# A change to a kernel

A Trainium2 kernel in raw Bass. Each change is traced through the code before it is run; then its result is given, and at the end why.

## The inputs

From the reference program:

~~~python
D_MODEL = 1024
BATCH = 1
SEQ = 2048
DEPTH = 1
N_MIXERS = 2
N_LRU = (DEPTH + N_MIXERS - 1) // N_MIXERS
N_SSD = DEPTH // N_MIXERS
CONV_W = 4
EPS = 1e-6
LRU_WIDTH = D_MODEL
LRU_HEADS = 8
LRU_BLOCK = LRU_WIDTH // LRU_HEADS
LRU_C = 8.0
SSD_D_INNER = 2 * D_MODEL
SSD_HEAD_DIM = 64
SSD_HEADS = SSD_D_INNER // SSD_HEAD_DIM
SSD_GROUPS = 4
SSD_HPG = SSD_HEADS // SSD_GROUPS
SSD_STATE = 128
SSD_CHUNK = 128
SSD_CONV_DIM = SSD_D_INNER + 2 * SSD_GROUPS * SSD_STATE
SSD_IN_DIM = SSD_D_INNER + SSD_CONV_DIM + SSD_HEADS
N_EXPERTS = 16
N_EXPERT_GROUPS = 4
EXPERTS_PER_GROUP = N_EXPERTS // N_EXPERT_GROUPS
TOP_K = 2
D_EXPERT = D_MODEL // 4
kernel_name = "hybrid_rglru_ssd_grouped_moe_adaln"
~~~

The reference program's inputs, by name, type and shape:

~~~text
x: float32 [1, 2048, 1024]
c: float32 [1, 1024]
ada_w: float32 [1, 1024, 6144]
ada_b: float32 [1, 6144]
norm1_g: float32 [1, 1024]
norm2_g: float32 [1, 1024]
lru_w_in: float32 [1, 1024, 2048]
lru_conv_w: float32 [1, 4, 1024]
lru_conv_b: float32 [1, 1024]
lru_wa: float32 [1, 8, 128, 128]
lru_ba: float32 [1, 1024]
lru_wx: float32 [1, 8, 128, 128]
lru_bx: float32 [1, 1024]
lru_lambda: float32 [1, 1024]
lru_w_out: float32 [1, 1024, 1024]
ssd_w_in: float32 [0, 1024, 5152]
ssd_conv_w: float32 [0, 4, 3072]
ssd_conv_b: float32 [0, 3072]
ssd_dt_bias: float32 [0, 32]
ssd_a_log: float32 [0, 32]
ssd_d: float32 [0, 32]
ssd_norm_g: float32 [0, 2048]
ssd_w_out: float32 [0, 2048, 1024]
router_w: float32 [1024, 16]
router_b: float32 [16]
moe_w_gate: float32 [1, 16, 1024, 256]
moe_w_up: float32 [1, 16, 1024, 256]
moe_w_down: float32 [1, 16, 256, 1024]
final_norm_g: float32 [1024]
~~~

## The kernel

This version passes the check below. Parts that the changes do not touch are left out, as marked.

~~~python
import concourse.bass as bass
from concourse import mybir
from contextlib import ExitStack
F32 = mybir.dt.float32
F32R = mybir.dt.float32r
I32 = mybir.dt.int32
ALU = mybir.AluOpType
ACT = mybir.ActivationFunctionType
AX = mybir.AxisListType
ds = bass.ds
P = 128
D = 1024
S = 2048
KD = D // P
NT = S // P
NB = 512
EPS = 1e-6
LRU_C = 8.0
CONV = 4
VROWS = 4 + CONV + 3
HALF = S // 2
E = 16
# ... lines 23 to 25 left out
TOPK = 2
MAXB = S * TOPK // P + E
LEAD = 3
WE = KD * 2 * FE + FE // P * D
SLOTS = E * S
LESS = 3
SKIP = 1 << 17
RING = 8
def at_least(it, k):
    return not isinstance(it, int) or it >= k
# ... lines 36 to 49 left out
def norm_and_lru(nc, sem, cst, io, cond, y_dram, mod_dram, slots):
    ctx = ExitStack()
    with ctx:
        at32 = lambda: -(-nc.sbuf_base // 32) * 32
        def sb(n, s, d=F32):
            at[n] = at32()
            return ctx.enter_context(nc.sbuf_tensor(n, s, d))
        at = {}
        over = lambda n, s, base, skip=0: nc.alloc_sbuf_tensor_at(n, s, F32, offset=at[base] + 4 * skip)
# ... lines 59 to 65 stand in the diff
        gw = sb("gate_w", [P, 2, P])
        gwh, gwl = sb("gate_w_hi", [P, 2, P], F32R), sb("gate_w_lo", [P, 2, P], F32R)
        vec, dec = sb("v_cols", [P, VROWS, KD]), sb("decay", [P, 2, KD])
# ... lines 69 to 74 stand in the diff
        zero = sb("zero3", [P, CONV - 1])
        XB, TR, TI, A, T, M, GE = [sb(n, [P, HALF]) for n in ("XB", "TR", "TI", "A", "T", "M", "GE")]
        XBh, XBl = sb("XBh", [P, NB], F32R), sb("XBl", [P, NB], F32R)
        carry = sb("carry", [P, 1])
# ... lines 79 to 86 stand in the diff
        px = [ps("px0", [P, NB]), ps("px1", [P, NB])]
        pg = [ps("pg0", [P, NB]), ps("pg1", [P, NB])]
# ... lines 89 to 94 stand in the diff
        x_in = [sem(f"x_in{u}") for u in range(len(XT))]
# ... lines 96 to 102 stand in the diff
        gw_in = sem("gw_in")
        s_a, s_b = sem("sp_a"), sem("sp_b")
        gw_hi_done, gw_lo_done, xbh_done, xbl_done = [sem(n) for n in ("gw_hi_done", "gw_lo_done", "xbh_done", "xbl_done")]
        x_mm, g_mm, gate_mm = sem("x_mm"), sem("g_mm"), sem("gate_mm")
        xu_ready, halo_ready, tap0, tap1, tap2, conv = [sem(n) for n in
                                                       ("xu_ready", "halo_ready", "tap0", "tap1", "tap2", "conv")]
        tr_ready, ti_ready, a_ready, sq_ready, m_ready = [sem(n) for n in
                                                          ("tr_ready", "ti_ready", "a_ready", "sq_ready", "m_ready")]
        root_ready, ix_ready, b_ready, scan_ready, carried, gelu, y_ready, y_out = [sem(n) for n in
                          ("root_ready", "ix_ready", "b_ready", "scan_ready", "carried", "gelu", "y_ready", "y_out")]
# ... lines 113 to 119 left out
        NH = HALF // NB
# ... lines 121 to 128 left out
        def _(sp):
            def load_gate(j):
                sp.nop(nofuse=True)
                sp.dma_start(raw["g"][:], w_v[:, :, ds(j * P, P)]).then_inc(raw_in["g"], 16)
            def load_gw(j):
                sp.nop(nofuse=True)
                sp.dma_start(gw[:, 0], io["lru_wa"][0, ds(j, 1)].rearrange("o i q -> (o i) q")).then_inc(gw_in, 16)
                sp.dma_start(gw[:, 1], io["lru_wx"][0, ds(j, 1)].rearrange("o i q -> (o i) q")).then_inc(gw_in, 16)
            def store_y(j, h):
                sp.wait_ge(y_ready, 2 * j + h + 1)
                sp.nop(nofuse=True)
                sp.dma_start(y_v[:, ds(j, 1), h * TH:(h + 1) * TH, :].rearrange("p o t n -> p (o t) n"),
                             M[:].rearrange("p (t n) -> p t n", n=P)).then_inc(y_out, 16)
            def fill_pads(j):
                sp.nop(nofuse=True)
                for i in range(E // KD):
                    for t in slots:
                        sp.dma_start(t[ds(j * (E // KD * S) + i * S, P), :], io["x"][0, 0:P, :]).then_inc(pad_filled, 16)
            def body(j, last):
                if not last:
                    sp.wait_ge(lo_done["x"], j + 1)
                    sp.dma_start(raw["x"][:], w_v[:, :, ds(j * P + (D + P), P)]).then_inc(raw_in["x"], 16)
# ... lines 151 to 154 left out
                if at_least(j, 1):
# ... lines 156 to 160 left out
            assert KD == 4 * D // NB
            def load_bias(m):
                sp.nop(nofuse=True)
                sp.dma_start(mrow[:], io["ada_b"][0:1, ds(m * NB + 2 * D, NB)]).then_inc(bias_in, 16)
            def store_mod(m):
                sp.wait_ge(mrow_ready, m + 1)
                sp.nop(nofuse=True)
                sp.dma_start(mod_dram[0:1, ds(m * NB, NB)], mrow[:]).then_inc(mo, 16)
                sp.wait_ge(mo, m * 16 + 16)
            def load_tile(it):
                if it >= XR:
# ... lines 172 to 178 stand in the diff
                     (io["norm1_g"][0], KD)]
            r0 = 0
# ... lines 181 to 193 stand in the diff
            store_mod(KD - 1)
            sp.wait_ge(y_out, 16 * 2 * KD)
            sp.wait_ge(pad_filled, 16 * 2 * E)
        @block.scalar
        def _(act):
            ada_v = io["ada_w"][0].rearrange("(p k) n -> p k n", k=KD)
            for q in range(KD // 2):
                act.dma_start(ada[:, 2 * q:2 * q + 2], ada_v[:, 2 * q:2 * q + 2, 0:2 * D]).then_inc(ada_in[q], 16)
# ... lines 202 to 208 stand in the diff
                act.wait_ge(ssq_ready, it)
                nc.scalar.activation(junk[:], xt[it % XR][:], ACT.Square, accum_out=ssq[:, it:it + 1]).then_inc(ssq_ready, 1)
# ... lines 211 to 265 stand in the diff
                nc.scalar.activation(TR[:, n * NB:(n + 1) * NB], pr[:], ACT.Tanh, scale=0.5,
                                     bias=gb[:, 0, ds(j, 1)]).then_inc(tr_ready, 1)
                act.nop(nofuse=True)
                nc.scalar.activation(TI[:, n * NB:(n + 1) * NB], pi[:], ACT.Tanh, scale=0.5,
                                     bias=gb[:, 1, ds(j, 1)]).then_inc(ti_ready, 1)
            def decay(hh, j, first):
                act.wait_ge(tr_ready, (hh + 1) * NH)
                if not first:
                    act.wait_ge(scan_ready, hh)
                act.nop(nofuse=True)
                nc.scalar.activation(T[:], TR[:], ACT.Tanh, scale=dec[:, 0, ds(j, 1)], bias=dec[:, 0, ds(j, 1)])
                act.nop(nofuse=True)
                nc.scalar.activation(A[:], TR[:], ACT.Exp, scale=dec[:, 1, ds(j, 1)], bias=dec[:, 1, ds(j, 1)])\
                    .then_inc(a_ready, 1)
                act.wait_ge(a_ready, hh + 1)
# ... lines 281 to 292 stand in the diff
            def branch(j, hh, n, begins, ends):
                c = hh * NH + n
# ... lines 295 to 301 stand in the diff
                    act.wait_ge(ix_ready, hh)
                act.nop(nofuse=True)
                nc.scalar.activation(XB[:, n * NB:(n + 1) * NB], xu[:, n, 0:NB], ACT.Identity,
                                     scale=cw[:, 0, ds(j, 1)], bias=cb[:, ds(j, 1)]).then_inc(tap0, 1)
            def halo(c, n, ends_channel):
                if not (isinstance(c, int) and c == 0):
                    act.wait_ge(conv, c)
                tail = zero[:] if ends_channel else xu[:, n, NB:]
                nc.scalar.activation(xu[:, 1 - n, 0:CONV - 1], tail, ACT.Copy).then_inc(halo_ready, 1)
            def high_xb(c, n):
# ... lines 312 to 314 left out
                nc.scalar.activation(XBh[:], XB[:, n * NB:(n + 1) * NB], ACT.Copy).then_inc(xbh_done, 1)
            def body(j, last):
                begins = not at_least(j, 1)
                for h in range(2):
                    hh = 2 * j + h
                    c = hh * NH
                    before = not (begins and h == 0)
                    jp = j if h == 1 else j - 1
                    if h == 0 and not begins:
                        act.wait_ge(g_mm, 4 * j)
                        convert("g", j)
                    if before:
                        gates_out(c - 1, 1, jp)
                    if h == 0 and not begins:
                        act.wait_ge(gw_in, 32 * (j + 1))
                        act.wait_ge(gate_mm, 4 * j)
# ... lines 331 to 344 stand in the diff
                    branch(j, hh, 1, begins, last)
# ... lines 346 to 354 stand in the diff
                        act.wait_ge(s_b, 13)
                    if before:
# ... lines 357 to 369 stand in the diff
        def _(dve):
            nc.vector.memset(zero[:], 0.0).then_inc(cond_ready, 1)
            dve.wait_ge(cth_ready, 1)
# ... lines 373 to 376 left out
            def weigh(k):
                if k % 2 == 0:
                    dve.wait_ge(ada_in[k // 2], 16)
                dve.wait_ge(acc_step, k)
                if k == 0:
                    nc.vector.tensor_scalar(acc[:], ada[:, 0], cond[:, 0:1], None, ALU.mult).then_inc(acc_step, 1)
                else:
                    nc.vector.scalar_tensor_tensor(acc[:], ada[:, k], cond[:, k:k + 1], acc[:], ALU.mult, ALU.add)\
                        .then_inc(acc_step, 1)
            def diagonal(it):
                dve.wait_ge(std_ready, it + 1)
                nc.vector.reciprocal(rstd[:, it:it + 1], std[:, it:it + 1]).then_inc(diag_ready, 1)
                dve.wait_ge(diag_ready, 2 * it + 1)
                if it >= NDIAG:
                    dve.wait_ge(turned, it - NDIAG + 1)
                if it < FIRST_SCALED:
                    nc.vector.tensor_scalar(diag[:, it % NDIAG], cst["ident"][:], rstd[:, it:it + 1], None, ALU.mult)\
                        .then_inc(diag_ready, 1)
                else:
                    nc.vector.tensor_scalar(xt[it % XR][:], xt[it % XR][:], rstd[:, it:it + 1], None, ALU.mult)\
                        .then_inc(diag_ready, 1)
            def columns():
                dve.wait_ge(rows_and_sums, 2)
                nc.vector.tensor_tensor(vec[:, 8:10], pg[1][:, 0:2 * KD].rearrange("p (a k) -> p a k", k=KD), vec[:, 8:10],
                                        ALU.add).then_inc(vec_ready, 1)
# ... lines 402 to 420 stand in the diff
            def low_gates(j):
                dve.wait_ge(gw_hi_done, j + 1)
                nc.vector.tensor_tensor(gwl[:], gw[:], gwh[:].bitcast(F32), ALU.subtract).then_inc(gw_lo_done, 1)
            weigh(0)
# ... lines 425 to 460 stand in the diff
            nc.vector.tensor_tensor(sp_t[:, 4], sp_t[:, 4], sp_t[:, 5], ALU.add).then_inc(s_b, 1)
            dve.wait_ge(s_b, 5)
            nc.vector.tensor_tensor(sp_t[:, 3], sp_t[:, 3], sp_t[:, 1], ALU.mult).then_inc(s_b, 1)
            nc.vector.reciprocal(sp_t[:, 5], sp_t[:, 4]).then_inc(s_b, 1)
# ... lines 465 to 476 stand in the diff
                nc.vector.tensor_tensor(M[:], M[:], GE[:], ALU.mult).then_inc(y_ready, 1)
            def mod_row(m):
                dve.wait_ge(msum, m + 1)
# ... lines 480 to 492 left out
            def scan(hh, starts, first):
                dve.wait_ge(b_ready, hh + 1)
                if not first:
# ... lines 496 to 500 left out
            def taps(j, c, n):
                xb = XB[:, n * NB:(n + 1) * NB]
                dve.wait_ge(tap0, c + 1)
                for w, before, done in ((1, None, tap1), (2, tap1, tap2), (3, tap2, conv)):
                    if before is not None:
                        dve.wait_ge(before, c + 1)
                    nc.vector.scalar_tensor_tensor(xb, xu[:, n, w:w + NB], cw[:, w, ds(j, 1)], xb,
                                                   ALU.mult, ALU.add).then_inc(done, 1)
            def low_xb(c, n):
# ... lines 510 to 512 left out
                nc.vector.tensor_tensor(XBl[:], XB[:, n * NB:(n + 1) * NB], XBh[:].bitcast(F32), ALU.subtract).then_inc(xbl_done, 1)
            def body(j, last):
                begins = not at_least(j, 1)
                for h in range(2):
                    hh = 2 * j + h
                    c = hh * NH
                    before = not (begins and h == 0)
                    if h == 0 and not begins:
                        low_weights("g", j)
                    if before:
                        gated_input(hh - 1)
                    if h == 0 and not begins:
                        low_gates(j)
                    if before:
                        root_arg(hh - 1)
# ... lines 528 to 551 stand in the diff
            scan_input(2 * KD - 1)
            scan(2 * KD - 1, False, False)
            finish(2 * KD)
        @block.gpsimd
        def _(pool):
            ada_v = io["ada_w"][0].rearrange("(p k) n -> p k n", k=KD)
            KH = KD // 4
            NM = 4 * D // NB
            def load(m, q):
# ... lines 561 to 570 stand in the diff
                    if k % KH == 0:
                        pool.wait_ge(stg_in[q % 2], m * 32 + 16 * (q // 2 + 1))
                    if k == 0:
                        if at_least(m, 1):
                            pool.wait_ge(msum, m)
                        pool.nop(nofuse=True)
                        nc.gpsimd.tensor_scalar(macc[:], stg[:, q % 2, k % KH], cond[:, k:k + 1], 0.0, ALU.mult, ALU.add).then_inc(ma, 1)
                        continue
                    pool.wait_ge(ma, m * KD + k)
                    pool.nop(nofuse=True)
                    nc.gpsimd.tensor_scalar(mtmp[:], stg[:, q % 2, k % KH], cond[:, k:k + 1], 0.0, ALU.mult, ALU.add).then_inc(mt, 1)
                    pool.wait_ge(mt, m * (KD - 1) + k)
                    nc.gpsimd.tensor_tensor(macc[:], macc[:], mtmp[:], ALU.add).then_inc(ma, 1)
                    if k % KH == KH - 1:
# ... lines 585 to 587 left out
                        elif not last:
# ... lines 589 to 593 left out
        @block.tensor
        def _(pe):
# ... lines 596 to 602 stand in the diff
                        last = nc.tensor.matmul(dst, rows, diag[:, it % NDIAG], start=True, stop=True)
                    else:
                        last = nc.tensor.transpose(dst, rows, cst["ident"][:])
# ... lines 606 to 624 stand in the diff
                return last
            def body(j, last):
                def gates(h, n):
                    c = (2 * j + h) * NH + n
                    if h == 0 and n == 0:
                        pe.wait_ge(gw_lo_done, j + 1)
                    pe.wait_ge(xbl_done, c + 1)
# ... lines 632 to 638 stand in the diff
                        last_mm = nc.tensor.matmul(dst[:], gwl[:, g], XBh[:], start=False, stop=True)
                    last_mm.then_inc(gate_mm, 1)
                def mod_sum():
                    pe.wait_ge(ma, KD * j + KD)
                    if at_least(j, 1):
                        pe.wait_ge(mrow_ready, j)
                    nc.tensor.matmul(pmod[:], cst["ones"][:], macc[:], start=True, stop=True).then_inc(msum, 1)
                for h in range(2):
# ... lines 647 to 671 stand in the diff
DOWN = KD * 2 * FE
NQ = 4
# ... lines 674 to 677 left out
def load_quarter(sp, io, w, raws, i, q):
    raw, arrived = raws[q][:], w["in"][q]
    src = lambda t: io[t][0, expert_at(i)].rearrange("(k p) f -> p k f", p=P)
    if q == NQ - 1:
        sp.dma_start(raw.rearrange("p (k n) -> p k n", n=D), src("moe_w_down")).then_inc(arrived, 16)
    else:
        ks = slice(QAT[q] // (2 * FE), QAT[q + 1] // (2 * FE))
        dst = raw.rearrange("p (k a f) -> p k a f", a=2, f=FE)
        sp.dma_start(dst[:, :, 0], src("moe_w_gate")[:, ks]).then_inc(arrived, 16)
        sp.dma_start(dst[:, :, 1], src("moe_w_up")[:, ks]).then_inc(arrived, 16)
def out_and_route(nc, ctx, sem, cst, io, dr, tab, w, g2row):
    if True:
        sb = lambda n, s, d=F32: ctx.enter_context(nc.sbuf_tensor(n, s, d))
        ps = lambda n, s: ctx.enter_context(nc.psum_tensor(n, s, F32))
# ... lines 692 to 696 left out
        w["over"] = lambda name, shape, slot, d=F32, skip=0: nc.alloc_sbuf_tensor_at(name, shape, d, offset=at + 4 * (slot * D + skip))
# ... lines 698 to 700 left out
        ssq, var, root0, part, rstd = [sb(n, [P, 2]) for n in ("b_ssq", "b_var", "b_root0", "b_part", "b_rstd")]
# ... lines 702 to 707 left out
        GT = 2
# ... lines 709 to 713 left out
        posf, later = sb("posf", [P, TOPK, GT]), sb("later", [P, TOPK, GT])
# ... lines 715 to 723 left out
        first, sole, second, flag = [sb(n, [P, MAXB]) for n in ("d_first", "d_sole", "d_second", "d_flag")]
# ... lines 725 to 727 left out
        pt = ps("b_pt", [P, D])
# ... lines 729 to 732 left out
        w.update(nhalf=nhalf, consts=consts, CONSTS=CONSTS)
# ... lines 734 to 740 left out
        w.update(sent=sent, sent_x=sent_x, tabled=tabled)
        yhi, ylo, mm, gated, resid = sem("b_yhi"), sem("b_ylo"), sem("b_mm"), sem("b_gated"), sem("b_resid")
        sqd, root_step, rooted, scaled, shifted = sem("b_sq"), sem("b_root_step"), sem("b_rooted"), sem("b_scaled"), sem("b_shifted")
        turned, hT_ready, routed, logit = sem("b_turned"), sem("b_hT_s"), sem("b_routed"), sem("b_logit")
# ... lines 745 to 790 left out
        def out_scalar(act):
            def high(it):
                u = it % 2
                act.wait_ge(y_in[u], it // 2 * 16 + 16)
                if it >= 2:
                    act.wait_ge(mm, it - 1)
                nc.scalar.activation(yh[u][:], yt[:, u], ACT.Copy).then_inc(yhi, 1)
            def squares(it):
                act.wait_ge(resid, it + 1)
                if it >= 2:
                    act.wait_ge(rooted, it - 1)
                nc.scalar.activation(gy[:], x2[:, it % RING], ACT.Square, scale=1.0 / 32,
                                     accum_out=ssq[:, it % 2:it % 2 + 1]).then_inc(sqd, 1)
            def evacuate(it):
                act.wait_ge(turned, it + 1)
                if it >= 1:
                    act.wait_ge(routed, it)
                else:
                    act.wait_ge(cols_ready, 5)
                nc.scalar.activation(hT[:], pt[:], ACT.Copy).then_inc(hT_ready, 1)
# ... lines 811 to 813 left out
            def high_w(q):
                act.wait_ge(w["in"][q], 16 * QLOADS[q])
                dst = w["hi"][:, QAT[q]:QAT[q + 1]] if q < NQ - 1 else w["dn"][:, 0:WE - DOWN]
                nc.scalar.activation(dst, w["raw"][q][:], ACT.Copy).then_inc(w["hi_done"], 1)
            high(0)
            for k in range(KD):
                act.wait_ge(wr_in[k // 2], 32)
                nc.scalar.activation(wo_hi[:, k], wr[:, k], ACT.Copy).then_inc(wo_h, 1)
# ... lines 822 to 838 left out
        def out_vector(dve):
# ... lines 840 to 845 left out
            def low(it):
                u = it % 2
                dve.wait_ge(yhi, it + 1)
                if it >= 2:
                    dve.wait_ge(mm, it - 1)
                v.tensor_tensor(yl[u][:], yt[:, u], yh[u][:].bitcast(F32), ALU.subtract).then_inc(ylo, 1)
# ... lines 852 to 867 left out
            def scale(it):
# ... lines 869 to 880 left out
            def softmax_in(g):
                done(v.tensor_reduce(mx[:], lg[:], AX.X, ALU.max))
                v.tensor_tensor(work[:], lg[:], wide(mx[:], E), ALU.subtract).then_inc(exp_in, 1)
# ... lines 884 to 932 left out
            for k in range(KD):
                dve.wait_ge(wo_h, k + 1)
                v.tensor_tensor(wo_lo[:, k], wr[:, k], wo_hi[:, k].bitcast(F32), ALU.subtract).then_inc(wo_l, 1)
# ... lines 936 to 940 left out
            v.tensor_reduce(shw[:], rwm[:].rearrange("p k e -> p e k"), AX.X, ALU.add).then_inc(cols_ready, 1)
# ... lines 942 to 947 left out
            def low_w(q):
                dve.wait_ge(w["hi_done"], q + 1)
                wcols = slice(QAT[q], QAT[q + 1])
                v.tensor_tensor(w["lo"][:, wcols], w["raw"][q][:], w["hi"][:, wcols].bitcast(F32),
                                ALU.subtract).then_inc(w["lo_done"][q % 2], 1)
# ... lines 953 to 1018 left out
            v.scalar_tensor_tensor(tab["convert"][:], sole[:], 128.0, eb[:], ALU.mult, ALU.add).then_inc(tabled, 1)
            dve.wait_ge(tabled, 1)
        def out_gpsimd(pool):
# ... lines 1022 to 1060 left out
            def shift(it):
# ... lines 1062 to 1101 left out
        def out_tensor(pe):
            def main(it, half, ks):
                u = it % 2
                for k in ks:
                    for h in (range(2) if half is None else (half,)):
                        tok, hcols = slice(k * P, (k + 1) * P), slice(h * NB, (h + 1) * NB)
# ... lines 1108 to 1111 left out
                        last = nc.tensor.matmul(po[u][:, hcols], yl[u][:, tok], wo_hi[:, k, hcols], start=False, stop=(k == KD - 1))
                return last
            def turn(it):
                pe.wait_ge(resid, it + 1)
                if it >= 1:
                    pe.wait_ge(hT_ready, it)
                for k in range(KD):
                    last = nc.tensor.transpose(pt[:, k * P:(k + 1) * P], x2[:, it % RING, k * P:(k + 1) * P], cst["ident"][:])
                last.then_inc(turned, 1)
            def route(it):
# ... lines 1122 to 1124 left out
                for k in range(KD):
                    last = nc.tensor.matmul(pl[:, 0:E], hT[:, k * P:(k + 1) * P], rwm[:, k], start=(k == 0), stop=(k == KD - 1))
# ... lines 1127 to 1131 left out
                nc.tensor.matmul(prank[:, 1, 0:GT * E], cst["ones"][:], m2d, start=True, stop=True).then_inc(ranked, 1)
# ... lines 1133 to 1136 left out
            nc.tensor.matmul(prank[:, 0, 0:E], cst["ones"][:], shw[:], start=True, stop=True).then_inc(shw_sum, 1)
# ... lines 1138 to 1155 left out
def experts(nc, ctx, sem, cst, io, tab, w, dr, g2row, out):
    if True:
        sb = lambda n, s, d=F32: ctx.enter_context(nc.sbuf_tensor(n, s, d))
        over = w["over"]
# ... lines 1160 to 1165 left out
        squares = over("e_sq", [P, D + 1], 9)
# ... lines 1167 to 1174 left out
        ssq, root0, part, rstd = [sb(n, [P, 1]) for n in ("e_ssq", "e_root0", "e_part", "e_rstd")]
# ... lines 1176 to 1183 left out
        gathered, turned, xh_ready, xl_ready = sem("gathered"), sem("e_turned"), sem("xh_ready"), sem("xl_ready")
        gu_mm, th_ready, tmp_ready, av_ready = sem("gu_mm"), sem("th_ready"), sem("tmp_ready"), sem("av_ready")
        av_turned, ah_ready = sem("av_turned"), sem("ah_ready")
        d_mm, y_ready = sem("d_mm"), sem("ey_ready")
        KF = FE // P
# ... lines 1189 to 1217 left out
        def low_w(dve, word):
            dues, e, off, before = word
# ... lines 1220 to 1226 left out
        def expert_gpsimd(pool):
# ... lines 1228 to 1244 left out
            def weigh(b, first=False):
                if first:
                    pool.wait_ge(fg_in, 16)
                else:
                    pool.wait_ge(out_done, b * 16)
                pool.wait_ge(acc_ready, b + 1)
                pool.nop(nofuse=True)
                nc.gpsimd.tensor_copy(idx_o[:], recs[:, ds(b, 1), 1]).then_inc(idx_o_ready, 1)
                pool.wait_ge(scaled_row, b + 1)
                nc.gpsimd.tensor_tensor(ob[:], obs[:], fg[:], ALU.mult).then_inc(out_ready, 1)
# ... lines 1255 to 1295 left out
        def expert_scalar(act):
# ... lines 1297 to 1341 left out
            def high_w(b, first=False):
                dues, e, off, before = convert_word(act, b)
# ... lines 1344 to 1417 left out
        def expert_vector(dve):
# ... lines 1419 to 1454 left out
            low = lambda b: low_w(dve, convert_word(dve, b))
# ... lines 1456 to 1491 left out
        def expert_tensor(pe):
            def turn(b):
                if isinstance(b, int) and b < LEAD:
                    pe.wait_ge(gathered, (b + 1) * 16)
                else:
                    pe.wait_ge(gathered, b * 32 + (32 - 16 * LEAD))
                for k in range(KD):
                    last = nc.tensor.transpose(tp[:, k * P:(k + 1) * P], xg[:, k * P:(k + 1) * P], cst["ident"][:])
                last.then_inc(turned, 1)
# ... lines 1501 to 1505 left out
            def gate_up(b, first=False, turn_before=False):
# ... lines 1507 to 1509 left out
                for k in range(KD):
# ... lines 1511 to 1515 left out
                    tok = slice(k * P, (k + 1) * P)
# ... lines 1517 to 1521 left out
                    last = nc.tensor.matmul(gu[:], xl[:, tok], hi, start=False, stop=(k == KD - 1))
# ... lines 1523 to 1559 left out
def build(nc, io, out):
    ctx = ExitStack()
    with ctx:
        sb = lambda n, s, d=F32: ctx.enter_context(nc.sbuf_tensor(n, s, d))
        sem = lambda n: ctx.enter_context(nc.semaphore(n))
        cst = {"ident": sb("ident", [P, P]), "ones": sb("ones", [P, P]), "eps": sb("eps", [P, 1])}
# ... lines 1566 to 1568 left out
        dr = {"y": y_dram, "mod": mod_dram,
              "rec": nc.dram_tensor("rec_scratch", (SLOTS, 4), I32, kind="Internal").ap(),
              "h": nc.dram_tensor("hn2_slots", (SLOTS, D), F32, kind="Internal").ap(),
              "x2": nc.dram_tensor("x2_slots", (SLOTS, D), F32, kind="Internal").ap()}
# ... lines 1573 to 1589 left out
        w = {"raw": [sb(f"w_raw{q}", [P, QAT[q + 1] - QAT[q]]) for q in range(2)], "in": [sem(f"raw_in{q}") for q in range(NQ)],
             "hi_done": sem("w_hi_done"), "lo_done": [sem("w_lo_done0"), sem("w_lo_done1")]}
# ... lines 1592 to 1644 left out
~~~

## The check

Each version is built for the chip and then run in the instruction-level simulator with its race detector on. The run must end, and the outputs must be finite and agree with the reference within bounds. A version can fail by a data race, a semaphore race, a deadlock, NaN or inf, wrong values, a read of memory that it has not written, or a refusal by the build. The simulator fills memory that was never written with NaN and refuses most reads of bytes that still belong to an earlier tile. The race detector takes semaphore waits and drains, with what follows from them, as order. Queue order serves between TensorE's matmuls and transposes, except in the row-tile case below; on another engine it does not order a compute instruction's write after an earlier compute instruction's read, whatever the distance. It also counts as data races, when nothing orders them, two engines on one PSUM bank and 32-partition quadrant, reads included; two matmuls from different row tiles of one tiling mode into one bank and quadrant; and two Pool instructions in which different Q7 cores both read or both write the same 16 partitions, the cores being counted from each operand's start partition. A wait on an engine's compute instruction covers its earlier compute instructions. Most reads of SBUF or PSUM bytes last written under another tensor's name are refused, padding included.

## Change 1, to the kernel above

~~~diff
--- before.py
+++ after.py
@@ -59,7 +59,6 @@
         ps = lambda n, s: ctx.enter_context(nc.psum_tensor(n, s, F32))
         hT_hi, hT_lo = sb("hT_hi", [P, KD, S], F32R), sb("hT_lo", [P, KD, S], F32R)
         ada = over("n_ada", [P, KD, 2 * D], "hT_hi")
-        zT = over("n_zT", [P, KD, S], "hT_lo")
         raw = {"x": sb("raw_x", [P, KD, P]), "g": sb("raw_g", [P, KD, P])}
         whi = {"x": sb("wx_hi", [P, KD, P], F32R), "g": sb("wg_hi", [P, KD, P], F32R)}
         wlo = {"x": sb("wx_lo", [P, KD, P], F32R), "g": sb("wg_lo", [P, KD, P], F32R)}
@@ -69,6 +68,7 @@
         lam, cb, gb, cw = vec[:, 0], vec[:, 1], vec[:, 2:4], vec[:, 4:4 + CONV]
         shift, scale, norm_g = vec[:, 8], vec[:, 9], vec[:, 10]
         sp_t = sb("sp_t", [P, 6, KD])
+        bias, part = sb("in_bias", [P, 2, KD]), sb("bias_part", [P, P])
         ct, cth = sb("n_c", [P, KD]), sb("n_cth", [P, KD])
         ssq, std, rstd = [sb(n, [P, NT]) for n in ("n_ssq", "n_std", "n_rstd")]
         xu = sb("xu", [P, 2, CONV - 1 + NB])
@@ -79,8 +79,9 @@
         stg = sb("stg", [P, 2, KD // 4, NB])
         mtmp = sb("mtmp", [P, NB])
         macc = sb("macc", [P, NB])
+        shifted = {True: over("w_shifted0", [P, KD, P], "stg"), False: over("w_shifted", [P, KD, P], "GE")}
         XT = ("A", "T", "M", "GE", "TI")
-        XR, NDIAG, FIRST_SCALED = len(XT), 4, 5
+        XR, NDIAG, FIRST_SCALED = len(XT), 4, 4
         acc = over("n_acc", [P, 2 * D], "stg")
         vrow, diag = over("v_rows", [VROWS * KD, P], "mtmp"), over("n_diag", [P, NDIAG, P], "macc")
         xt = [over("n_x_" + n, [P, D], n) for n in XT]
@@ -89,6 +90,7 @@
         pt = [ps("n_pt0", [P, D]), ps("n_pt1", [P, D])]
         pr, pi = pt[0][:, 0:NB], pt[0][:, NB:]
         pmod, junk = pt[1][:, 0:NB], TR
+        pbias = {True: pg[1][:, 4 * KD:4 * KD + 2], False: pt[1][:, NB:NB + 2]}
         mrow = sb("mod_row", [1, NB])
         raw_in = {"x": sem("raw_x_in"), "g": sem("raw_g_in")}
         c_in, rows_in, ada_in = sem("c_in"), sem("rows_in"), [sem(f"ada_in{k}") for k in range(KD // 2)]
@@ -96,7 +98,7 @@
         cth_ready, cond_ready, acc_step = sem("cth_ready"), sem("cond_ready"), sem("acc_step")
         rows_and_sums, vec_ready = sem("rows_and_sums"), sem("vec_ready")
         ssq_ready, std_ready, diag_ready = [sem(n) for n in ("ssq_ready", "std_ready", "diag_ready")]
-        turned, zT_ready, v_dve, v_act = sem("turned"), sem("zT_ready"), sem("v_dve"), sem("v_act")
+        turned, prepared, bias_mm, bias_ready = sem("turned"), sem("w_prepared"), sem("bias_mm"), sem("bias_ready")
         hi_ready, lo_ready = sem("hi_ready"), sem("lo_ready")
         hi_done = {"x": sem("wx_hi_done"), "g": sem("wg_hi_done")}
         lo_done = {"x": sem("wx_lo_done"), "g": sem("wg_lo_done")}
@@ -172,7 +174,6 @@
                     sp.wait_ge(turned, it - XR + 1)
                 sp.dma_start(xt[it % XR][:], io["x"][0, it * P:(it + 1) * P, :]).then_inc(x_in[it % XR], 16)
             sp.dma_start(ct[:], io["c"][0].rearrange("(p k) -> p k", k=KD)).then_inc(c_in, 16)
-            load_tile(0)
             by_row = lambda a: a.rearrange("(r n) -> r n", n=P)
             rows = [(io[n][0], KD) for n in ("lru_lambda", "lru_conv_b", "lru_ba", "lru_bx")]
             rows += [(io["lru_conv_w"][0].rearrange("w d -> (w d)"), CONV * KD), (io["ada_b"][0, 0:2 * D], 2 * KD),
@@ -181,13 +182,12 @@
             for src, n in rows:
                 sp.dma_start(vrow[r0:r0 + n, :], by_row(src)).then_inc(rows_in, 16)
                 r0 += n
-            for it in range(1, XR):
-                load_tile(it)
             sp.dma_start(raw["x"][:], w_v[:, :, D:D + P]).then_inc(raw_in["x"], 16)
             load_gate(0)
             load_gw(0)
             load_bias(0)
-            for it in range(XR, NT):
+            sp.wait_ge(ada_in[2], 16)
+            for it in range(NT):
                 load_tile(it)
             channels(sp, body)
             store_y(KD - 1, 1)
@@ -202,7 +202,7 @@
             act.wait_ge(c_in, 16)
             nc.scalar.activation(cth[:], ct[:], ACT.Tanh, scale=0.5).then_inc(cth_ready, 1)
             def convert(br, j):
-                act.wait_ge(raw_in[br], 16 * (j + 1))
+                act.wait_ge(prepared, 6 * j + (2 if br == "x" else 5))
                 nc.scalar.activation(whi[br][:], raw[br][:], ACT.Copy).then_inc(hi_done[br], 1)
             def squares(it):
                 act.wait_ge(x_in[it % XR], it // XR * 16 + 16)
@@ -211,55 +211,49 @@
                 act.wait_ge(ssq_ready, it + 1)
                 nc.scalar.activation(std[:, it:it + 1], ssq[:, it:it + 1], ACT.Sqrt, scale=1.0 / D,
                                      bias=cst["eps"][:]).then_inc(std_ready, 1)
-            def evacuate(it):
+            def high(it):
+                if it == 0:
+                    act.wait_ge(acc_step, KD)
                 act.wait_ge(turned, it + 1)
-                nc.scalar.activation(zT[:, :, it * P:(it + 1) * P], pt[it % 2][:].rearrange("p (k n) -> p k n", k=KD),
-                                     ACT.Copy).then_inc(zT_ready, 1)
-            def finish_group(g):
-                toks = slice(g * NB, (g + 1) * NB)
-                act.wait_ge(vec_ready, 3)
-                act.wait_ge(zT_ready, (g + 1) * NB // P)
-                for m in range(KD // 2):
-                    e, o = 2 * m, 2 * m + 1
-                    nc.scalar.activation(zT[:, o, toks], zT[:, o, toks], ACT.Identity, scale=scale[:, o:o + 1],
-                                         bias=shift[:, o:o + 1]).then_inc(v_act, 1)
-                    act.wait_ge(v_dve, g * KD // 2 + m + 1)
-                    nc.scalar.activation(hT_hi[:, e, toks], zT[:, e, toks], ACT.Copy).then_inc(hi_ready, 1)
-                    act.wait_ge(v_act, g * KD // 2 + m + 1)
-                    nc.scalar.activation(hT_hi[:, o, toks], zT[:, o, toks], ACT.Copy).then_inc(hi_ready, 1)
-            for it in range(4):
-                squares(it)
-            evacuate(0)
-            squares(4)
-            evacuate(1)
-            convert("x", 0)
-            evacuate(2)
-            squares(5)
-            evacuate(3)
-            convert("g", 0)
-            act.wait_ge(gw_in, 32)
-            nc.scalar.activation(gwh[:], gw[:], ACT.Copy).then_inc(gw_hi_done, 1)
-            squares(6)
+                nc.scalar.activation(hT_hi[:, :, it * P:(it + 1) * P], pt[it % 2][:].rearrange("p (k n) -> p k n", k=KD),
+                                     ACT.Copy).then_inc(hi_ready, 1)
+            def bias_column(br, j):
+                a = 0 if br == "x" else 1
+                act.wait_ge(bias_mm, 2 * j + a + 1)
+                act.nop(nofuse=True)
+                nc.scalar.activation(bias[:, a, ds(j, 1)], pbias[not at_least(j, 1)][:, a:a + 1], ACT.Copy)\
+                    .then_inc(bias_ready, 1)
+                act.wait_ge(bias_ready, 2 * j + a + 1)
             act.wait_ge(vec_ready, 1)
             nc.scalar.activation(sp_t[:, 0], lam, ACT.Abs).then_inc(s_a, 1)
             act.wait_ge(s_a, 1)
             nc.scalar.activation(sp_t[:, 1], sp_t[:, 0], ACT.Exp, scale=-1.0).then_inc(s_a, 1)
-            evacuate(4)
-            squares(7)
-            squares(8)
-            finish_group(0)
-            for it in range(5, 8):
-                evacuate(it)
-            for it in range(9, 12):
-                squares(it)
-            finish_group(1)
             act.wait_ge(s_b, 1)
             nc.scalar.activation(sp_t[:, 3], sp_t[:, 2], ACT.Ln).then_inc(s_a, 1)
             act.wait_ge(cond_ready, 1)
             nc.scalar.activation(xu[:, 0, 0:CONV - 1], zero[:], ACT.Copy).then_inc(halo_ready, 1)
-            evacuate(8)
-            evacuate(9)
-            squares(12)
+            squares(0)
+            squares(1)
+            squares(2)
+            act.wait_ge(gw_in, 32)
+            nc.scalar.activation(gwh[:], gw[:], ACT.Copy).then_inc(gw_hi_done, 1)
+            squares(3)
+            high(0)
+            high(1)
+            squares(4)
+            high(2)
+            high(3)
+            convert("x", 0)
+            squares(5)
+            high(4)
+            squares(6)
+            high(5)
+            squares(7)
+            high(6)
+            convert("g", 0)
+            high(7)
+            squares(8)
+            squares(9)
             def gates_out(c, n, j):
                 act.wait_ge(gate_mm, c + 1)
                 act.nop(nofuse=True)
@@ -281,12 +275,16 @@
                 if not first:
                     act.wait_ge(y_out, 16 * hh)
                 nc.scalar.activation(M[:], A[:], ACT.Square).then_inc(sq_ready, 1)
-            def gelus(hh, first):
+            def gelus(hh, j, first, later):
+                if later is not None:
+                    act.wait_ge(prepared, later)
                 for n in range(NH):
                     act.wait_ge(g_mm, hh * NH + n + 1)
                     if n == 0 and not first:
                         act.wait_ge(y_ready, hh)
-                    nc.scalar.activation(GE[:, n * NB:(n + 1) * NB], pg[n][:], ACT.Gelu_apprx_tanh).then_inc(gelu, 1)
+                    act.nop(nofuse=True)
+                    nc.scalar.activation(GE[:, n * NB:(n + 1) * NB], pg[n][:], ACT.Gelu_apprx_tanh,
+                                         bias=bias[:, 1, ds(j, 1)]).then_inc(gelu, 1)
             def root(hh):
                 act.wait_ge(m_ready, hh + 1)
                 nc.scalar.activation(M[:], T[:], ACT.Sqrt, scale=0.25).then_inc(root_ready, 1)
@@ -295,7 +293,8 @@
                 act.wait_ge(x_mm, c + 1)
                 if not (begins and c < 2):
                     act.wait_ge(conv, c - 1)
-                nc.scalar.activation(xu[:, n, CONV - 1:], px[n][:], ACT.Copy).then_inc(xu_ready, 1)
+                act.nop(nofuse=True)
+                nc.scalar.activation(xu[:, n, CONV - 1:], px[n][:], ACT.Identity, bias=bias[:, 0, ds(j, 1)]).then_inc(xu_ready, 1)
                 act.wait_ge(xu_ready, c + 1)
                 act.wait_ge(halo_ready, c + 1)
                 if n == 0 and not (begins and c == 0):
@@ -331,14 +330,16 @@
                         nc.scalar.activation(gwh[:], gw[:], ACT.Copy).then_inc(gw_hi_done, 1)
                     if before:
                         decay(hh - 1, jp, begins and h == 1)
-                        gelus(hh - 1, begins and h == 1)
+                        gelus(hh - 1, jp, begins and h == 1, 6 * j + 6 if h == 0 else None if last else 6 * j + 9)
+                    if h == 0:
+                        bias_column("x", j)
                     branch(j, hh, 0, begins, last)
                     halo(c, 0, False)
                     if begins and h == 0:
-                        squares(13)
-                        evacuate(10)
-                        evacuate(11)
-                        squares(14)
+                        high(8)
+                        high(9)
+                        squares(10)
+                        squares(11)
                     if before:
                         root(hh - 1)
                     high_xb(c, 0)
@@ -346,9 +347,18 @@
                     if not (last and h == 1):
                         halo(c + 1, 1, h == 1)
                     if begins and h == 0:
+                        high(10)
+                        squares(12)
+                        high(11)
+                        squares(13)
+                        high(12)
+                        squares(14)
+                        high(13)
                         squares(15)
-                        for it in range(12, NT):
-                            evacuate(it)
+                        high(14)
+                        high(15)
+                    if h == 0:
+                        bias_column("g", j)
                     if h == 1 and not last:
                         convert("x", j + 1)
                     if h == 0 and begins:
@@ -357,13 +367,10 @@
                         act.wait_ge(b_ready, hh)
                     gates_out(c, 0, j)
                     high_xb(c + 1, 1)
-                    if begins and h == 0:
-                        finish_group(2)
-                        finish_group(3)
                 if last:
                     gates_out(4 * KD - 1, 1, j)
                     decay(2 * KD - 1, j, False)
-                    gelus(2 * KD - 1, False)
+                    gelus(2 * KD - 1, j, False, None)
                     root(2 * KD - 1)
             channels(act, body)
         @block.vector
@@ -402,19 +409,24 @@
                 dve.wait_ge(vec_ready, 2)
                 nc.vector.scalar_tensor_tensor(scale, scale, 1.0, norm_g, ALU.add, ALU.mult).then_inc(vec_ready, 1)
                 dve.wait_ge(vec_ready, 3)
-            def finish_group(g):
-                toks = slice(g * NB, (g + 1) * NB)
-                dve.wait_ge(zT_ready, (g + 1) * NB // P)
-                def value(k):
-                    nc.vector.tensor_scalar(zT[:, k, toks], zT[:, k, toks], scale[:, k:k + 1], shift[:, k:k + 1],
-                                            ALU.mult, ALU.add).then_inc(v_dve, 1)
-                value(0)
-                for k in range(KD):
-                    if k % 2 == 0 and k + 2 < KD:
-                        value(k + 2)
-                    dve.wait_ge(hi_ready, g * KD + k + 1)
-                    nc.vector.tensor_tensor(hT_lo[:, k, toks], zT[:, k, toks], hT_hi[:, k, toks].bitcast(F32),
-                                            ALU.subtract).then_inc(lo_ready, 1)
+            def low(it):
+                dve.wait_ge(hi_ready, it + 1)
+                toks = slice(it * P, (it + 1) * P)
+                nc.vector.tensor_tensor(hT_lo[:, :, toks], pt[it % 2][:].rearrange("p (k n) -> p k n", k=KD),
+                                        hT_hi[:, :, toks].bitcast(F32), ALU.subtract).then_inc(lo_ready, 1)
+            by_key = lambda a: a.unsqueeze(2).to_broadcast([P, KD, P])
+            def scale_weights(br, j):
+                i = 6 * j + (0 if br == "x" else 3)
+                dve.wait_ge(raw_in[br], 16 * (j + 1))
+                if br == "g" or at_least(j, 1):
+                    dve.wait_ge(prepared, i)
+                nc.vector.tensor_tensor(shifted[not at_least(j, 1)][:], raw[br][:], by_key(shift), ALU.mult).then_inc(prepared, 1)
+                dve.wait_ge(prepared, i + 1)
+                nc.vector.tensor_tensor(raw[br][:], raw[br][:], by_key(scale), ALU.mult).then_inc(prepared, 1)
+            def bias_sums(br, j):
+                if br == "g" or at_least(j, 1):
+                    dve.wait_ge(bias_mm, 2 * j + (0 if br == "x" else 1))
+                nc.vector.tensor_reduce(part[:], shifted[not at_least(j, 1)][:].rearrange("p k n -> p n k"), AX.X, ALU.add).then_inc(prepared, 1)
             def low_weights(br, j):
                 dve.wait_ge(hi_done[br], j + 1)
                 nc.vector.tensor_tensor(wlo[br][:], raw[br][:], whi[br][:].bitcast(F32), ALU.subtract).then_inc(lo_done[br], 1)
@@ -425,36 +437,14 @@
             dve.wait_ge(rows_and_sums, 1)
             nc.vector.tensor_copy(vec[:].rearrange("p r k -> p (r k)"), pg[0][:, 0:VROWS * KD]).then_inc(vec_ready, 1)
             weigh(1)
-            diagonal(0)
-            weigh(2)
-            diagonal(1)
-            weigh(3)
-            diagonal(2)
-            weigh(4)
-            weigh(5)
-            diagonal(3)
-            diagonal(4)
-            weigh(6)
-            weigh(7)
-            low_weights("x", 0)
-            diagonal(5)
-            low_weights("g", 0)
-            low_gates(0)
-            diagonal(6)
-            columns()
-            diagonal(7)
-            finish_group(0)
-            for it in range(8, 12):
-                diagonal(it)
             dve.wait_ge(s_a, 2)
             nc.vector.tensor_scalar(sp_t[:, 2], sp_t[:, 1], 1.0, None, ALU.add).then_inc(s_b, 1)
-            finish_group(1)
-            diagonal(12)
-            diagonal(13)
+            weigh(2)
             dve.wait_ge(s_b, 1)
             nc.vector.tensor_scalar(sp_t[:, 4], sp_t[:, 2], -1.0, None, ALU.add).then_inc(s_b, 1)
             dve.wait_ge(s_b, 2)
             nc.vector.tensor_scalar(sp_t[:, 5], sp_t[:, 4], 0.0, None, ALU.is_equal).then_inc(s_b, 1)
+            weigh(3)
             dve.wait_ge(s_b, 3)
             dve.wait_ge(s_a, 3)
             nc.vector.tensor_tensor(sp_t[:, 3], sp_t[:, 3], sp_t[:, 5], ALU.add).then_inc(s_b, 1)
@@ -465,12 +455,42 @@
             dve.wait_ge(s_b, 7)
             nc.vector.tensor_tensor(sp_t[:, 3], sp_t[:, 3], sp_t[:, 5], ALU.mult).then_inc(s_b, 1)
             nc.vector.tensor_scalar(sp_t[:, 0], lam, -1.0, 0.0, ALU.mult, ALU.max).then_inc(s_b, 1)
+            weigh(4)
             dve.wait_ge(s_b, 9)
             nc.vector.tensor_tensor(sp_t[:, 3], sp_t[:, 3], sp_t[:, 0], ALU.add).then_inc(s_b, 1)
             dve.wait_ge(s_b, 10)
             nc.vector.tensor_scalar(dec[:, 0], sp_t[:, 3], LRU_C / 2, None, ALU.mult).then_inc(s_b, 1)
             nc.vector.tensor_scalar(dec[:, 1], sp_t[:, 3], -LRU_C / 2, None, ALU.mult).then_inc(s_b, 1)
             nc.vector.tensor_scalar(gb, gb, 0.5, None, ALU.mult).then_inc(s_b, 1)
+            weigh(5)
+            diagonal(0)
+            diagonal(1)
+            weigh(6)
+            weigh(7)
+            diagonal(2)
+            diagonal(3)
+            low(0)
+            low(1)
+            columns()
+            scale_weights("x", 0)
+            low(2)
+            bias_sums("x", 0)
+            low(3)
+            diagonal(4)
+            low_weights("x", 0)
+            diagonal(5)
+            low(4)
+            diagonal(6)
+            low(5)
+            scale_weights("g", 0)
+            diagonal(7)
+            low(6)
+            bias_sums("g", 0)
+            low_weights("g", 0)
+            low_gates(0)
+            low(7)
+            diagonal(8)
+            diagonal(9)
             def finish(hh):
                 dve.wait_ge(carried, hh)
                 dve.wait_ge(gelu, hh * NH)
@@ -528,24 +548,42 @@
                     taps(j, c, 0)
                     if before:
                         scan_input(hh - 1)
+                    if begins and h == 0:
+                        low(8)
+                        low(9)
+                        diagonal(10)
+                        diagonal(11)
                     low_xb(c, 0)
-                    if begins and h == 0:
-                        diagonal(14)
                     if before:
                         scan(hh - 1, h == 1, begins and h == 1)
                     taps(j, c + 1, 1)
                     if begins and h == 0:
+                        low(10)
+                        diagonal(12)
+                        low(11)
+                        diagonal(13)
+                        low(12)
+                        diagonal(14)
+                        low(13)
                         diagonal(15)
+                        low(14)
+                        low(15)
                     if h == 1 and not last:
                         low_weights("x", j + 1)
                     low_xb(c + 1, 1)
-                    if begins and h == 0:
-                        finish_group(2)
-                        finish_group(3)
                     if before:
                         finish(hh)
+                    if h == 0 and not last:
+                        if before:
+                            dve.wait_ge(y_ready, hh)
+                        scale_weights("x", j + 1)
+                        bias_sums("x", j + 1)
                     if h == 1:
                         mod_row(j)
+                        if not last:
+                            dve.wait_ge(y_ready, hh)
+                            scale_weights("g", j + 1)
+                            bias_sums("g", j + 1)
             channels(dve, body)
             gated_input(2 * KD - 1)
             root_arg(2 * KD - 1)
@@ -561,10 +599,10 @@
                 pool.dma_start(stg[:, q % 2], ada_v[:, q * KH:(q + 1) * KH, ds(m * NB + 2 * D, NB)])\
                     .then_inc(stg_in[q % 2], 16)
             pool.wait_ge(cond_ready, 3)
-            pool.wait_ge(rows_and_sums, 2)
+            pool.wait_ge(prepared, 6)
             load(0, 0)
             load(0, 1)
-            pool.wait_ge(turned, NT)
+            pool.wait_ge(turned, NDIAG)
             def body(m, last):
                 for k in range(KD):
                     q = k // KH
@@ -596,7 +634,7 @@
             def turn(it):
                 pe.wait_ge(diag_ready, 2 * it + 2)
                 if it >= 2:
-                    pe.wait_ge(zT_ready, it - 1)
+                    pe.wait_ge(lo_ready, it - 1)
                 for k in range(KD):
                     rows, dst = xt[it % XR][:, k * P:(k + 1) * P], pt[it % 2][:, k * P:(k + 1) * P]
                     if it < FIRST_SCALED:
@@ -606,19 +644,23 @@
                 last.then_inc(turned, 1)
             pe.wait_ge(rows_in, 16 * 7)
             nc.tensor.transpose(pg[0][:, 0:VROWS * KD], vrow[:], cst["ident"][0:VROWS * KD, 0:VROWS * KD]).then_inc(rows_and_sums, 1)
-            for it in range(5):
-                turn(it)
+            turn(0)
+            turn(1)
             pe.wait_ge(acc_step, KD)
             for b in range(2 * KD):
                 last = nc.tensor.matmul(pg[1][:, b:b + 1], acc[:, b * P:(b + 1) * P], cst["ones"][:, 0:1], start=True, stop=True)
             last.then_inc(rows_and_sums, 1)
-            for it in range(5, 8):
+            for it in range(2, 5):
                 turn(it)
+            def bias_column(br, j):
+                a = 0 if br == "x" else 1
+                nc.tensor.matmul(pbias[not at_least(j, 1)][:, a:a + 1], part[:], cst["ones"][:, 0:1],
+                                 start=True, stop=True).then_inc(bias_mm, 1)
             def project(br, dst, tok, fresh=False):
+                if fresh:
+                    pe.wait_ge(lo_ready, (tok + NB) // P)
                 for k in range(KD):
                     cols = slice(tok, tok + NB)
-                    if fresh:
-                        pe.wait_ge(lo_ready, tok // NB * KD + k + 1)
                     nc.tensor.matmul(dst[:], whi[br][:, k], hT_hi[:, k, cols], start=(k == 0), stop=False)
                     nc.tensor.matmul(dst[:], whi[br][:, k], hT_lo[:, k, cols], start=False, stop=False)
                     last = nc.tensor.matmul(dst[:], wlo[br][:, k], hT_hi[:, k, cols], start=False, stop=(k == KD - 1))
@@ -632,7 +674,7 @@
                     if at_least(j, 1) or c >= 1:
                         pe.wait_ge(ti_ready, c)
                     else:
-                        pe.wait_ge(zT_ready, NT - 1)
+                        pe.wait_ge(lo_ready, NT)
                     for g, dst in ((0, pr), (1, pi)):
                         nc.tensor.matmul(dst[:], gwh[:, g], XBh[:], start=True, stop=False)
                         nc.tensor.matmul(dst[:], gwh[:, g], XBl[:], start=False, stop=False)
@@ -647,25 +689,34 @@
                     hh = 2 * j + h
                     if h == 0:
                         pe.wait_ge(lo_done["x"], j + 1)
+                        if not at_least(j, 1):
+                            bias_column("x", j)
                     for n in range(NH):
                         if at_least(j, 1) or h:
                             pe.wait_ge(xu_ready, hh * NH + n - 1)
                         project("x", px[n], (h * NH + n) * NB, not at_least(j, 1)).then_inc(x_mm, 1)
+                        if h == 0 and n == 0 and at_least(j, 1):
+                            bias_column("g", j)
                         if h == 0 and not at_least(j, 1):
-                            turn(8 + 2 * n)
-                            turn(9 + 2 * n)
+                            for it in range(5 + 3 * n, 8 + 3 * n):
+                                turn(it)
                     if h == 1:
-                        if not at_least(j, 1):
-                            pe.wait_ge(zT_ready, NT)
                         mod_sum()
+                        if not last:
+                            pe.wait_ge(prepared, 6 * j + 9)
+                            bias_column("x", j + 1)
                     if h == 0:
                         pe.wait_ge(lo_done["g"], j + 1)
                     for n in range(NH):
                         if at_least(j, 1) or h:
                             pe.wait_ge(gelu, hh * NH + n - 1)
+                        if h == 0 and n == 0 and not at_least(j, 1):
+                            bias_column("g", j)
+                        if h == 0 and n == 1 and not at_least(j, 1):
+                            pe.wait_ge(bias_ready, 2)
                         project("g", pg[n], (h * NH + n) * NB).then_inc(g_mm, 1)
                         if h == 0 and n == 0 and not at_least(j, 1):
-                            for it in range(12, NT):
+                            for it in range(11, NT):
                                 turn(it)
                         gates(h, n)
             channels(pe, body)
~~~

### Trace

1. Hunks in order.
 - `zT` is dropped; it was an overlay on `hT_lo`.
 - `bias` and `part` are added, 64 + 512 bytes per partition.
 - `shifted[True]` overlays `stg`, `shifted[False]` overlays `GE`; `FIRST_SCALED` goes 5 to 4.
 - `pbias[True]` is pg[1] columns 32:34; `pbias[False]` is pt[1] columns 512:514.
 - Semaphores `prepared`, `bias_mm`, `bias_ready` replace `zT_ready`, `v_dve`, `v_act`.
 - SP: tile loads move behind `ada_in[2]`.
 - ACT: `high` writes hT_hi from PSUM; `bias_column` copies PSUM to `bias`; `gelus` and `branch` take a bias; the prelude is reordered.
 - DVE: `low`, `scale_weights`, `bias_sums` are added; prelude and body are reordered.
 - Pool: waits on `prepared` 6 and `turned` 4.
 - PE: turns are redistributed, `bias_column` added, `project` waits on `lo_ready` per token tile.

2. Algebra. h = z*scale + shift, so W^T h = (W*scale)^T z + W^T shift. `raw` is multiplied by scale in place, `shifted` is W*shift, `part` sums it over k, and the ones matmul sums it over partitions: out[m] = sum over p of part[p, m]. The x bias enters at `xu` before the convolution, and the halo is zero at a channel's start, as before. The values agree.

3. Overlay on `stg`. `acc` is read by PE up to `rows_and_sums` 2. DVE `columns()` waits for 2 before `scale_weights("x", 0)` writes `shifted[True]`. Counts of `prepared`: x gives 1, 2, 3 and g gives 4, 5, 6. Pool's first load into `stg` follows `pool.wait_ge(prepared, 6)`, the last read of that overlay. Ordered.

4. `hT_hi` over `ada`: is ada still being read at `high(0)`? `act.wait_ge(acc_step, KD)` closes it.

5. Transposes. turn(it) overwrites pt[it%2]; the earlier readers are `high(it-2)` on ACT and `low(it-2)` on DVE. `low` waits `hi_ready`, and PE waits `lo_ready, it - 1`, so both readers are finished. ACT and DVE read the same bank one after the other. One PSUM input per `tensor_tensor` is legal under the Trainium skill's PSUM page.

6. Could the first channel deadlock? PE: turns 0, 1, sums, 2 to 4, project x n=0 (lo_ready 4), turns 5 to 7, project n=1 (lo_ready 8), turns 8 to 10. turn(4) needs diagonal(4), which needs squares(4) and turned 1. `low_weights("x", 0)` needs convert x, behind high(3). diagonal(8) and (9) need squares(8) and (9), behind high(7), and turn(7) precedes them. turn(10) needs diagonal(10), hence squares(10), after high(9). Project g n=1 needs bias_ready 2, which ACT gives after high(15); turns 11 to 15 come before it. gates(0, 0) needs xbl_done 1, which DVE gives without bias_ready. No cycle shows.

7. Bank of `pbias[True]`, j = 0. PE writes column 32 after lo_done["x"] 1; ACT reads it; PE writes column 33 later in the same bank. Is ACT's read finished? Before the second write PE has passed turn(10), which waits lo_ready 9, hence low(8), hi_ready 9, and ACT's high(8), which follows ACT's own wait for bias_ready 1. Ordered. Project g n=1 into pg[1] waits `bias_ready, 2`. Also ordered.

8. `part` for j = 0. bias_sums x is prepared 3; PE reads it after lo_done["x"] 1, a later DVE instruction. bias_sums g waits bias_mm 1, and PE's g read follows lo_done["g"] 1. Ordered.

9. `part` for j = 1, column x. In body 0, h = 1, PE runs `pe.wait_ge(prepared, 6 * j + 9)`, that is 9, then `bias_column("x", 1)`. Counts for x,1: 7, 8, 9. Good. DVE's `bias_sums("x", 1)` waits bias_mm 2. Good.

10. `part` for j = 1, column g. DVE at the end of body 0, h = 1 runs `low_weights("x", 1)`, `low_xb(3, 1)`, `finish`, `mod_row(0)`, the y_ready wait, `scale_weights("g", 1)` (prepared 10, 11), and `bias_sums("g", 1)` (prepared 12), which writes `part`. PE in body 1, h = 0:
 - `pe.wait_ge(lo_done["x"], 2)`;
 - xu_ready 4*1 - 1 = 3;
 - project x into px[0];
 - `if h == 0 and n == 0 and at_least(j, 1): bias_column("g", j)`, reading `part`.
 Does any wait cover prepared 12? lo_done["x"] 2 comes from `low_weights("x", 1)`, which precedes `scale_weights("g", 1)` on DVE. xu_ready 3 is c = 2, in body 0. The last gates of body 0 wait xbl_done 4, also before the sum; gelu 2 at project g of body 0 reaches only prepared 9 through `later`. ACT waits prepared 12 in body 1's `gelus`, but its next signal that PE takes is xu_ready 5, first awaited at h = 1, n = 0. So the read of `part` is not ordered after the write; on an early PE it sees x's column sums.

11. The bank on the same line. ACT's `bias_column("x", 1)` reads pt[1] column 512 after gelus in body 1. PE's g column writes 513, same bank and quadrants, with no wait on bias_ready 3. The n=1 wait is xu_ready 4, which is c = 3, still body 0. The PSUM page requires semaphores per bank and quadrant; none stands here.

12. Does the middle trip differ? For j = 4 the write is prepared 30 and PE holds lo_done["x"] 5, xu_ready 15; the same gap. The body of `channels` is left out, so a barrier between trips cannot be excluded by print, but no barrier would cover step 11, since both accesses lie within one body.

13. `shifted[False]` over `GE`. GE's last reader is `finish`, and DVE waits y_ready before writing. `gelus` waits prepared 6j+6 or 6j+9 before overwriting. Tile 13 in GE was turned before low(13). Closed.

14. Weighing: steps 10 and 11 give two unordered pairs at PE's `bias_column("g", j)` for j >= 1, on every schedule as far as order goes; step 11 is independent of unseen lines. Wrong values could follow only by timing, and the detector meets the race first. Forecast: a data race on `part` or on the bank of `pbias[False]`.

Verdict before the run: it fails with a data race (chance of passing: 6 in 100).

### Result

The version failed with a data race.

~~~text
RaceCondition: Single-core race (core 0)
READ(bias_part) without proper synchronization with prior op WRITE(bias_part) which is DVE instruction #114, but this READ is only synchronized with DVE instructions through #109.
Prior Instruction I-1140 : DVE TensorReduce wait:S[bias_mm]>=3 out=[dt.float32@bias_part_set:[[128, 128], [1, 128]]] in=[dt.float32@w_shifted_74_set:[[1024, 128], [1, 128], [128, 8]]] op=AluOpType.add axis=AxisListType.X  update:S[w_prepared]++1
Current Instruction I-2073 :  PE Matmult out=[dt.float32@n_pt1_set+513:[[1024, 128], [1, 1]]] in=[dt.float32@ones_set:[[128, 128], [1, 1]], dt.float32@bias_part_set:[[128, 128], [1, 128]]] start_tensor_calc=True stop_tensor_calc=True tile_size=(128, 128) tile_position=(0, 0)  update:S[bias_mm]++1
~~~

## Trying a fix

Step 10 found this fault: the READ is PE's `bias_column("g", 1)`, the matmul I-2073 into `n_pt1` column 513; the WRITE is DVE #114, `bias_sums("g", 1)`, which waits `bias_mm` 3 and gives `prepared` 12. PE holds DVE only through #109. Step 11's bank gap stands on the same line.

~~~diff
--- before.py
+++ after.py
@@ -697,4 +697,6 @@
                         project("x", px[n], (h * NH + n) * NB, not at_least(j, 1)).then_inc(x_mm, 1)
                         if h == 0 and n == 0 and at_least(j, 1):
+                            pe.wait_ge(prepared, 6 * j + 6)
+                            pe.wait_ge(bias_ready, 2 * j + 1)
                             bias_column("g", j)
                         if h == 0 and not at_least(j, 1):
~~~

`prepared` 6j+6 covers the g sum, and `bias_ready` 2j+1 covers ACT's read of the x column in that bank. DVE gives the first at the end of body j-1; ACT gives the second before it needs `x_mm` of body j, so no cycle shows. The next increment of each semaphore follows a wait for the awaited count. PE's next x column is covered by `xbl_done` 4j+2. Left-out lines and later trips, which the first run never reached, are the remaining risk. Chance of passing: 82 in 100.

The patched version passed the check.

The run confirms that the two waits together close the pair in the message and that no deadlock or wrong value follows; the patched version was not run on a chip. The patch cures the fault. The `bias_ready` wait was not tried alone, so only the code supports it. PE now holds the second x projection of a later trip until ACT has read the x column. The change is kept whole.

## Why change 1 failed

The rule, stated by the Trainium skill's architecture page, is that engines run independently and only semaphores order them. A wait on one DVE instruction covers the earlier ones, never a later one such as the refill of `part`. Before the change no such buffer existed: PE's projections read only weights, covered by `lo_done`, and `hT_hi` and `hT_lo`.

A chip could be harmed too: an early PE would read other sums as the g bias. The unguarded pair on one bank and quadrant can raise a collision, as the PSUM page says.

The trace in hindsight. The forecast was right, and step 10 decided it.

One statement in step 10 is false: "its next signal that PE takes is xu_ready 5, first awaited at h = 1, n = 0". In body 1, ACT's `gelus` at h = 0 waits `prepared` 12 and then signals gelu 3, which PE awaits at h = 0 before the first g projection (2*2 + 0 - 1 = 3). That still comes after `bias_column("g", 1)`, so the finding stands.

In step 6, "which DVE gives without bias_ready" holds only for count 2. DVE's `taps` for c = 0 wait for `tap0` 1, which ACT gives after its wait for `bias_ready` 1, so `xbl_done` 1 does rest on that count. ACT gives `bias_ready` 1 once PE has issued the x column, before `gates(0, 0)`, so there is still no cycle.

Step 11's bank pair is not in the message; the code supports it, and the patched version does not have it, through the `bias_ready` wait. Step 12 left open a barrier in the omitted `channels`; the message shows that none ordered the pair on `part`.

To carry over. When a helper that reads a shared scratch buffer is called from several places, check for each call that a wait covers that call's own refill of the buffer, in a later trip too, and not merely an earlier instruction of the producing engine. Where its results share a PSUM bank, check also that the reader of the previous result is awaited.
